# A change to a kernel

A Trainium2 kernel in Tile. Each change is traced through the code before it is run; then its result is given, and at the end why.

## The inputs

From the reference program:

~~~python
D_MODEL = 1024
BATCH = 1
SEQ = 256
DEPTH = 2
CTX_LEN = 256
GRID_W = 64
HEAD_DIM = 64
ROPE_BASE = 10000.0
Q_BLOCK = 128
EPS = 1e-6
N_MOD = 9
N_BRANCH = 4
BRANCH_W = D_MODEL // 2
A_Q_HEADS = BRANCH_W // HEAD_DIM
A_KV_HEADS = 2
A_GROUP = A_Q_HEADS // A_KV_HEADS
B_CH = BRANCH_W
CONV_W = 31
C_HEADS = BRANCH_W // (2 * HEAD_DIM)
C_V_DIM = 2 * HEAD_DIM
D_GROUPS = 4
D_GROUP_CH = BRANCH_W // D_GROUPS
D_FF = 256 * ((8 * D_MODEL // 3 + 255) // 256)
ATTN_SCALE = HEAD_DIM ** -0.5
IN_SIZES = (A_Q_HEADS * HEAD_DIM, A_KV_HEADS * HEAD_DIM, A_KV_HEADS * HEAD_DIM,
            2 * B_CH,
            C_HEADS * 2 * HEAD_DIM, C_HEADS * 2 * HEAD_DIM, C_HEADS * C_V_DIM,
            D_GROUPS * D_GROUP_CH,
            N_BRANCH * D_MODEL)
IN_COLS = sum(IN_SIZES)
kernel_name = 'hybrid_prefix_dit_block'
_drawn_inputs = setup_inputs
def setup_inputs(seed: int = 0) -> dict:
    key = jax.random.key(seed)
    ks = jax.random.split(key, 21)
    def nrm(k, shape, scale):
        return jax.random.normal(k, shape, jnp.float32) * scale
    return {
        'x': nrm(ks[0], (BATCH, SEQ, D_MODEL), 1.0),
        'c': nrm(ks[1], (BATCH, D_MODEL), 1.0),
        'ctx': nrm(ks[2], (BATCH, CTX_LEN, D_MODEL), 1.0),
        'c_ctx': nrm(ks[3], (D_MODEL,), 1.0),
        'ada_w': nrm(ks[4], (DEPTH, D_MODEL, N_MOD * D_MODEL), 0.5 * D_MODEL ** -0.5),
        'ada_b': nrm(ks[5], (DEPTH, N_MOD * D_MODEL), 0.01),
        'norm_g': 1.0 + nrm(ks[6], (DEPTH, 3, D_MODEL), 0.02),
        'ffn_w1': nrm(ks[7], (DEPTH, 2, D_MODEL, D_FF), D_MODEL ** -0.5),
        'ffn_w3': nrm(ks[8], (DEPTH, 2, D_MODEL, D_FF), D_MODEL ** -0.5),
        'ffn_w2': nrm(ks[9], (DEPTH, 2, D_FF, D_MODEL), D_FF ** -0.5),
        'w_in': nrm(ks[10], (DEPTH, D_MODEL, IN_COLS), D_MODEL ** -0.5),
        'qk_norm_a': 1.0 + nrm(ks[11], (DEPTH, 2, HEAD_DIM), 0.02),
        'conv_w': nrm(ks[12], (DEPTH, CONV_W, B_CH), CONV_W ** -0.5),
        'conv_b': nrm(ks[13], (DEPTH, B_CH), 0.01),
        'conv_ln_g': 1.0 + nrm(ks[14], (DEPTH, B_CH), 0.02),
        'conv_ln_b': nrm(ks[15], (DEPTH, B_CH), 0.01),
        'diff_lam': nrm(ks[16], (DEPTH, 4, HEAD_DIM), 0.1),
        'diff_subln_g': 1.0 + nrm(ks[17], (DEPTH, C_V_DIM), 0.02),
        'w_branch': nrm(ks[18], (DEPTH, N_BRANCH, BRANCH_W, D_MODEL), BRANCH_W ** -0.5),
        'w_out': nrm(ks[19], (DEPTH, D_MODEL, D_MODEL), D_MODEL ** -0.5),
        'final_g': 1.0 + nrm(ks[20], (D_MODEL,), 0.02),
    }
def setup_inputs(seed=0):
    import zlib
    import numpy as np
    out = dict(_drawn_inputs(seed))
    spreads = {}
    factors = {'ada_b': 3.831,
     'norm_g': 6.366,
     'qk_norm_a': 8.0,
     'conv_b': 30.493,
     'conv_ln_g': 31.728,
     'conv_ln_b': 60.013,
     'diff_lam': 3.535,
     'diff_subln_g': 27.154,
     'final_g': 8.793}
    for name, (base, spread) in spreads.items():
        noise = np.random.default_rng([zlib.crc32(name.encode()), seed]).standard_normal(out[name].shape)
        drawn = base * np.exp(spread * noise) if base else spread * noise
        out[name] = jnp.asarray(drawn.astype(out[name].dtype))
    for name, factor in factors.items():
        out[name] = (out[name] * factor).astype(out[name].dtype)
    return out
~~~

## The kernel

This version passes the check below. Parts that the changes do not touch are left out, as marked.

~~~python
import math
from contextlib import ExitStack, nullcontext
import numpy as np
import concourse.bacc as bacc
import concourse.bass as bass
import concourse.tile as tile
from concourse import mybir
from concourse.bass_utils import run_bass_kernel_spmd
F32 = mybir.dt.float32
F32R = mybir.dt.float32r
AF = mybir.ActivationFunctionType
ALU = mybir.AluOpType
AX = mybir.AxisListType
E = mybir.EngineType
PSUM = bass.MemoryType.PSUM
L, D, FF = 2, 1024, 2816
DB, FB = D // 128, FF // 128
T = 256
EPS = 1e-6
A_Q, A_K, A_V, B_A, B_G, C_Q, C_K, C_V, D_U, GATE = (
    0, 512, 640, 768, 1280, 1792, 2304, 2816, 3328, 3840)
TAPS = 31
PAD = 15
LAT, CTX, ALL = slice(0, T), slice(T, 2 * T), slice(0, 2 * T)
N_CHUNKS = L * ((2 * 3 * DB * FB + DB * 62 + 16 * DB + 64) // 8 + 72)
def a_cols(j):
    return np.concatenate([np.arange(64 * j, 64 * j + 64), np.arange(256 + 64 * j, 256 + 64 * j + 64)])
SMALL = {}
# ... lines 29 to 36 left out
N_SMALL = _at + 24
CONSTS = {}
# ... lines 39 to 43 left out
N_CONST = _at
EARLY = CONSTS["cos"][0]
def constants():
    out = np.zeros((128, N_CONST), np.float32)
    def put(name, a):
        o, w = CONSTS[name]
        out[:, o:o + w] = a
# ... lines 51 to 55 left out
    ang = np.tile(np.concatenate([row, row, col, col], axis=1).T, (2, 1))
# ... lines 57 to 70 left out
def lambda_init(l):
    return 0.8 - 0.6 * math.exp(-0.3 * l)
def spread(main, *sides):
    total, at = sum(c for c, _ in main), 0.0
    done = [0] * len(sides)
    for c, step in main:
        step()
        at += c
        for i, side in enumerate(sides):
            upto = min(len(side), int(len(side) * at / total + 1e-6))
            for f in side[done[i]:upto]:
                f()
            done[i] = upto
def stepped(steps, costs):
    return [(c, lambda: next(steps)) for c in costs]
class Chunk:
    def __init__(self, hi, lo):
        self.hi, self.lo = hi, lo
    def __getitem__(self, k):
        return self.hi[:, k], self.lo[:, k]
    def wide(self, k):
        return tuple(t[:, k:k + 4].rearrange("p a b -> p (a b)") for t in (self.hi, self.lo))
class Build:
    def __init__(self, nc, tc, es, d):
        self.nc, self.tc, self.d = nc, tc, d
        self.order = []
        self.after = self.region = None
        pool = lambda name, **kw: es.enter_context(tc.tile_pool(name=name, **kw))
        self.fix = pool("fix", bufs=1)
        self.wp = pool("wp", bufs=3)
        self.tmp = pool("tmp", bufs=2)
        self.ps = pool("ps", bufs=1, space=PSUM)
        self.dram = pool("dram", bufs=1, space=bass.MemoryType.DRAM)
        f = self.fix
        self.small = f.tile([128, N_SMALL], F32, name="small")
        self.const = f.tile([128, EARLY], F32, name="const")
        self.h = f.tile([128, DB, 2 * T], F32, name="h")
        self.nh = f.tile([128, DB, 2 * T], F32R, name="nh")
        self.nl = f.tile([128, DB, 2 * T], F32R, name="nl")
        self.st = f.tile([128, DB, 32], F32, name="st")
        self.mod = [f.tile([128, 72, 2], F32, name=f"mod{l}") for l in range(L)]
        self.lam = [f.tile([128, 4], F32, name=f"lam{l}") for l in range(L)]
        self.eps = f.tile([128, 1], F32, name="eps")
        self.zero = f.tile([128, 1], F32, name="zero")
    def sm(self, *key):
        o, w = SMALL[key if len(key) > 1 else key[0]]
        return self.small[:, o:o + w]
    def cst(self, name):
        o, w = CONSTS[name]
        return self.const[:, o:o + w] if o < EARLY else self.late[:, o - EARLY:o - EARLY + w]
    def temp(self, name, n=512):
        return self.tmp.tile([128, n], F32, tag="t", name=name, bufs=4)
    def held(self, name, n=512):
        return self.tmp.tile([128, n], F32, tag="held", name=name, bufs=2)
    def acc(self, name):
        return self.ps.tile([128, 512], F32, tag="acc", name=name, bufs=2)
    def pair(self, name):
        return self.ps.tile([128, 512], F32, tag="pair", name=name, bufs=2)
    def aux(self, name):
        return self.ps.tile([128, 512], F32, tag="aux", name=name, bufs=4)
    def raw(self, desc, pool=None, tag="raw", bufs=3, soon=True):
        i = len(self.order)
        self.order.append(desc)
        r = (pool or self.wp).tile([128, 1024], F32, tag=tag, name=f"{tag}{i}", bufs=bufs)
        with self.tc.high_priority() if soon else nullcontext():
            self.nc.sync.dma_start(out=r, in_=self.d["wst"][i])
        return r
    def cut(self, r, low="vector", pool=None, bufs=3, into=None):
        i = len(self.order)
        with self.tc.high_priority():
            if into is None:
                hi, lo = ((pool or self.wp).tile([128, 8, 128], F32R, tag=n, name=f"{n}{i}", bufs=bufs) for n in ("hi", "lo"))
            else:
                hi, lo = (into[:, c].rearrange("p (a b) -> p a b", a=8) for c in (0, 1))
            hv, lv = (t.rearrange("p a b -> p (a b)") for t in (hi, lo))
            self.nc.scalar.activation(out=hv, in_=r, func=AF.Copy)
            getattr(self.nc, low).tensor_tensor(out=lv, in0=r, in1=hv.bitcast(F32), op=ALU.subtract)
        return Chunk(hi, lo)
    def chunk(self, desc):
        return self.cut(self.raw(desc))
    def columns(self, name, idx, cols):
        return [(name, idx, np.arange(128 * k, 128 * k + 128), cols) for k in range(8)]
    def column(self, name, idx, cols):
        return self.chunk(self.columns(name, idx, cols))
    def mm3(self, out, w, x, start, stop):
        mm = self.nc.tensor.matmul
        mm(out, w[0], x[0], start=start, stop=False)
        mm(out, w[0], x[1], start=False, stop=False)
        mm(out, w[1], x[0], start=False, stop=stop)
    def split(self, hi, lo, src, scale=1.0):
        nc = self.nc
        nc.scalar.activation(out=hi, in_=src, func=AF.Copy, scale=scale)
        if scale == 1.0:
            nc.vector.tensor_tensor(out=lo, in0=src, in1=hi.bitcast(F32), op=ALU.subtract)
        else:
            nc.vector.scalar_tensor_tensor(out=lo, in0=src, scalar=scale, in1=hi.bitcast(F32), op0=ALU.mult,
                                           op1=ALU.subtract)
    def n(self, k, cols):
        return self.nh[:, k, cols], self.nl[:, k, cols]
    def start(self, pool):
# ... lines 171 to 175 left out
        raw, columns, banks = [], [], {}
        first = [(f"p{n}_{i}", f"ffn_w{n}", i) for i in (0, 1) for n in (1, 3)]
        groups = [range(a, b) for a, b in ((0, 1), (1, 2), (2, 4), (4, 6), (6, 8))]
        loaded = (1, 2, 3, 4, 4)
        for gi, group in enumerate(groups):
# ... lines 181 to 186 left out
            raw.append(pool.tile([128, DB, 256 * n], F32, name=f"adaraw{gi}"))
# ... lines 188 to 198 left out
        for cols in (LAT, CTX):
            q = pool.tile([128, DB, T], F32, tag="q", name=f"q{cols.start}", bufs=1)
# ... lines 201 to 235 left out
        c = pool.tile([128, 2, D], F32, tag="q", name="condrow", bufs=1)
        nc.sync.dma_start(out=c, in_=d["cond"])
        nc.scalar.activation(out=c, in_=c, func=AF.Silu)
        self.cond = self.dram.tile([128, 2, D], F32, name="cond", tag="cond", bufs=1)
        nc.sync.dma_start(out=self.cond, in_=c)
    def ada(self, l, m, pool):
        nc = self.nc
        raw, st = [], {}
        def load(k):
            raw.append(self.raw([("ada_w", (l,), np.arange(128 * k, 128 * k + 128),
                                  (m * D + 32 * g + (np.arange(DB) * 128)[:, None] + np.arange(32)[None, :]).ravel())
                                 for g in range(4)], pool, "adaraw", DB - 1, False))
        def step(k):
            if k == 0:
                st["ps"] = self.aux(f"ada{l}{m}")
            for g in range(4):
                nc.tensor.matmul(st["ps"][32 * g:32 * g + 32, 0:256], self.st[:, k, :], raw[k][:, 256 * g:256 * g + 256],
                                 start=k == 0, stop=k == DB - 1)
            if k == 0:
                load(DB - 1)
        def end():
            t = self.temp(f"adat{l}{m}", 256)
            nc.vector.transpose(out=t, in_=st["ps"][:, 0:256])
            self.modulated(l, m, t.rearrange("p (b r) -> p b r", r=32)[:, :, 0:2])
        for k in range(DB - 1):
            load(k)
        return [lambda k=k: step(k) for k in range(DB)], end
    def ada_rows(self, l, ms, cond, products):
        nc = self.nc
        nc.sync.dma_start(out=cond, in_=self.cond)
        def step(m, b):
            r = self.raw([("ada_w.T", (l,), m * D + 128 * b + np.arange(128), np.arange(D))])
            for s in range(2):
                nc.vector.scalar_tensor_tensor(out=products[:, s], in0=r, scalar=1.0, in1=cond[:, s], op0=ALU.mult,
                                               op1=ALU.mult, accum_out=self.mod[l][:, m * DB + b, s:s + 1])
            if b == DB - 1:
                self.modulated(l, m, self.mod[l][:, m * DB:(m + 1) * DB, :])
        return [lambda m=m, b=b: step(m, b) for m in ms for b in range(DB)]
    def modulated(self, l, m, x, blocks=slice(0, DB)):
        nc = self.nc
        n = blocks.stop - blocks.start
        v = self.mod[l][:, m * DB + blocks.start:m * DB + blocks.stop, :]
        wide = lambda a: a[:, blocks].unsqueeze(2).broadcast_to([128, n, 2])
        nc.vector.tensor_tensor(out=v, in0=x, in1=wide(self.sm("ada_b", l)[:, m * DB:(m + 1) * DB]), op=ALU.add)
        if m in (1, 4, 7):
            nc.vector.scalar_tensor_tensor(out=v, in0=v, scalar=1.0,
                                           in1=wide(self.sm("norm_g", l)[:, (m // 3) * DB:(m // 3 + 1) * DB]),
                                           op0=ALU.add, op1=ALU.mult)
        elif m in (2, 8):
            nc.vector.tensor_scalar(out=v, in0=v, scalar1=0.5, scalar2=None, op0=ALU.mult)
    def square(self, b, cols):
        nc = self.nc
        n = cols.stop - cols.start
        if b == 0:
            if cols.start == 0:
                self.ssum = self.held("ssum")
            nc.scalar.activation(out=self.ssum[:, cols], in_=self.h[:, b, cols], func=AF.Square)
            return lambda: None
        s = self.aux(f"sq{b}")
        nc.scalar.activation(out=s[:, 0:n], in_=self.h[:, b, cols], func=AF.Square)
        return lambda: nc.vector.tensor_tensor(out=self.ssum[:, cols], in0=self.ssum[:, cols], in1=s[:, 0:n], op=ALU.add)
    def rstd(self, x, n, count, name, heads=1):
        nc = self.nc
        ps = self.aux(f"{name}_ps")
# ... lines 300 to 303 left out
        r = self.tmp.tile([128, 8], F32, tag="rs", name=f"{name}_s", bufs=2)
        nc.vector.tensor_reduce(out=r[:, 0:m], in_=ps[:, 0:n].rearrange("p (m f) -> p m f", m=m), axis=AX.X, op=ALU.add)
        nc.scalar.activation(out=r[:, 0:m], in_=r[:, 0:m], func=AF.Sqrt, scale=1.0 / count, bias=self.eps)
        nc.vector.reciprocal(out=r[:, 0:m], in_=r[:, 0:m])
        w = self.tmp.tile([128, 512], F32, tag="rstd", name=f"{name}_w", bufs=1)
        nc.vector.tensor_copy(out=w[:, 0:n].rearrange("p (m f) -> p m f", m=m),
                              in_=r[:, 0:m].unsqueeze(2).broadcast_to([128, m, n // m]))
        def turn(ps=ps):
            for i in range(nt):
                nc.tensor.transpose(ps[:, 128 * i:128 * i + 128], w[:, 128 * i:128 * i + 128], self.cst("ident"))
            return ps[:, 0:n]
        return turn
    def norm_parts(self, l, which, s, r, pooled=()):
# ... lines 317 to 320 left out
        def mods(b):
            i = 3 * which * DB + b
            return md[:, i + DB, s:s + 1], md[:, i, s:s + 1]
        def start(b):
            t[b] = self.temp(f"nt{b}", T)
            scale, shift = mods(b)
            if b in pooled:
                nc.vector.tensor_tensor(out=t[b], in0=self.h[:, b, cols], in1=r, op=ALU.mult)
                nc.gpsimd.tensor_scalar(out=t[b], in0=t[b], scalar1=scale, scalar2=shift, op0=ALU.mult, op1=ALU.add)
            else:
                nc.vector.scalar_tensor_tensor(out=t[b], in0=self.h[:, b, cols], scalar=scale, in1=r, op0=ALU.mult,
                                               op1=ALU.mult)
        def high(b):
            if b in pooled:
                nc.scalar.activation(out=self.nh[:, b, cols], in_=t[b], func=AF.Copy)
            else:
                nc.scalar.activation(out=self.nh[:, b, cols], in_=t[b], func=AF.Identity, bias=mods(b)[1])
        def low(b):
            hi, lo = self.nh[:, b, cols], self.nl[:, b, cols]
            if b in pooled:
                nc.gpsimd.tensor_tensor(out=lo, in0=t[b], in1=hi.bitcast(F32), op=ALU.subtract)
            else:
                nc.vector.scalar_tensor_tensor(out=lo, in0=t[b], scalar=mods(b)[1], in1=hi.bitcast(F32), op0=ALU.add,
                                               op1=ALU.subtract)
        return start, high, low
    def norm(self, l, which, s, r):
        pooled = (3, 6)
        start, high, low = self.norm_parts(l, which, s, r, pooled)
        def step(i):
            if i - 2 in pooled:
                low(i - 2)
            if i < DB:
                start(i)
            if 0 <= i - 1 < DB:
                high(i - 1)
            if i >= 2 and i - 2 not in pooled:
                low(i - 2)
        return [lambda i=i: step(i) for i in range(DB + 2)]
    def norm_rstd(self, l, which, s):
        return self.rstd(self.ssum[:, (LAT, CTX)[s]], T, D, f"n{l}{which}{s}")
    def park(self, cols):
        self.parked = self.dram.tile([DB, 128, 512], F32, name="parked", tag="parked", bufs=1)
        for b in range(DB):
            self.nc.sync.dma_start(out=self.parked[b, :, cols], in_=self.h[:, b, cols])
    def project(self, l, m, b, block, n, x, w, h0=None, warm=False):
        p = self.acc(f"pr{l}{m}{b}")
        for k in range(n):
            self.mm3(p[:, 0:w], block(b, k), [t[:, 0:w] for t in x(k)], k == 0, k == n - 1)
            if k == n - 1:
                self.epilogue(l, m, b, p, slice(0, w), h0)()
                if warm:
                    t = self.tmp.tile([128, 1], F32, tag="warm", name="warm", bufs=1)
                    self.nc.scalar.activation(out=t, in_=self.ssum[:, 0:1], func=AF.Sqrt)
            if k % 8 == 7 or k == n - 1:
                yield
    def epilogue(self, l, m, b, p, cols, h0=None):
        h = self.h[:, b]
        for s, c in enumerate((LAT, CTX)):
            if cols.start <= c.start < cols.stop:
                self.nc.vector.scalar_tensor_tensor(out=h[:, c], in0=p[:, c], scalar=self.mod[l][:, m * DB + b, s:s + 1],
                                                    in1=(h if h0 is None else h0)[:, c], op0=ALU.mult, op1=ALU.add)
        return self.square(b, cols)
    def close(self, l, m, last, block, n, x, w, h0s, closing, fill=(), fill_end=None, early=0):
        l2, which, first = closing
        two = lambda i: (self.acc, self.pair) if i < 2 else (self.aux, self.aux)
        banks = {b: [p(f"{n}{l}{m}{b}") for p, n in zip(two(i), ("pr", "prc"))] for i, b in enumerate(reversed(last))}
        def product(s, b, k):
            c = (LAT, CTX)[s]
            self.mm3(banks[b][s][:, c], block(b, k), [t[:, c] for t in x(k)], k == 0, k == n - 1)
# ... lines 390 to 394 left out
        for b, k in todo:
            block(b, k)
        raws = [self.raw(c) for c in first]
        self.region = self.tc.manual_schedule(engines={E.PE, E.DVE, E.Activation, E.Pool})
        self.region.__enter__()
        self.first = []
        split = lambda i, low="vector": self.first.append(self.cut(raws[i], low))
        for b, k in todo:
            product(0, b, k)
            if k == n - 1:
                self.epilogue(l, m, b, banks[b][0], LAT, h0s.get(b))()
                if w == T:
                    split(len(self.first), "gpsimd")
        beside = [lambda a=a: product(1, *a) for a in todo] if w > T else list(fill)
        for f in beside[:4]:
# ... lines 410 to 413 left out
        if w == T:
            split(2, "gpsimd")
        elif not early:
            split(0, "gpsimd")
        r = turn()
        for f in beside[8:]:
# ... lines 420 to 423 left out
            def end(b):
                adds[b] = self.epilogue(l, m, b, banks[b][1], CTX, h0s.get(b))
# ... lines 426 to 436 left out
        if not early:
            split(1)
        split(2, "gpsimd")
        self.after = self.context(l2, which)
    def context(self, l, which):
        turn = []
        def norm():
            for f in self.norm(l, which, 1, turn[0]()):
                f()
        return [lambda: turn.append(self.norm_rstd(l, which, 1)), norm]
    def halves(self, banks, widths):
        alone = not self.after
        for part in (LAT, CTX):
            todo = [(i, k) for i, n in enumerate(widths) if n >= part.stop for k in range(DB)]
            for i, k in sorted(todo, key=lambda x: x[1]) if alone else todo:
                self.mm3(banks[i][:, part], self.first[i][k], self.n(k, part), k == 0, k == DB - 1)
                if part is LAT and (i, k) in ((0, 7), (1, 2)) and self.after:
                    self.after.pop(0)()
        self.region.__exit__(None, None, None)
    def ffn_first(self, l, j):
        return [self.columns(n, (l, j), np.arange(128 * i, 128 * i + 128))
                for n, i in (("ffn_w1", 0), ("ffn_w3", 0), ("ffn_w1", 1))]
    def ffn(self, l, j, streams, rounds, closing):
# ... lines 460 to 462 left out
        with self.tc.tile_pool(name=f"ffn{l}{j}", bufs=1) as pool:
            gh = pool.tile([128, FB, w], F32R, name="gh")
            gl = pool.tile([128, FB, w], F32R, name="gl")
            spare = lambda i, name, dt: pool.tile([128, 2, D], dt, tag=f"spare{i}", name=name, bufs=1)
# ... lines 467 to 473 left out
            def column(name, i, key, bank):
                if key in early:
                    return early[key]
                wk = self.column(name, (l, j), np.arange(128 * i, 128 * i + 128))
                p = bank(key)
                for k in range(DB):
                    self.mm3(p[:, cols], wk[k], self.n(k, cols), k == 0, k == DB - 1)
                return p
            def up(i):
                p1 = column("ffn_w1", i, f"p1_{i}", self.acc)
                yield
                p3 = column("ffn_w3", i, f"p3_{i}", self.pair)
                s = self.temp(f"s{i}")
                nc.scalar.activation(out=s[:, cols], in_=p1[:, cols], func=AF.Silu)
                nc.vector.tensor_tensor(out=s[:, cols], in0=s[:, cols], in1=p3[:, cols], op=ALU.mult)
                self.split(gh[:, i, cols], gl[:, i, cols], s[:, cols])
                yield
            def block(m, k):
                c, r = divmod(m * FB + k, 8)
                if c not in chunks:
                    raw = self.raw([("ffn_w2", (l, j), np.arange(128 * k, 128 * k + 128),
                                     np.arange(128 * b, 128 * b + 128)) for b, k in todo[8 * c:8 * c + 8]])
                    at = c - (DB * FB // 8 - 5) if closing else -1
                    chunks[c] = self.cut(raw, into=spare(at, f"w2_{c}", F32R) if at in (0, 1) else None)
                return chunks[c][r]
# ... lines 499 to 502 left out
            main += [s for b in range(last) for s in stepped(down(b), (8, 8, 6))]
            spread(main[:8])
            if l == j == 0:
                self.lambdas()
            spread(main[8:-3], self.ada_rows(*rounds, spare(0, "cond", F32), spare(1, "prods", F32)) if rounds else ())
            spread(main[-3:])
            if closing:
                self.close(l, m, (DB - 2, DB - 1), block, FB, lambda k: (gh[:, k], gl[:, k]), w, {}, closing, early=4)
    def lambdas(self):
        nc = self.nc
        raw, prod = self.temp("lamraw", 512), self.temp("lamprod", 256)
# ... lines 514 to 517 left out
        for l, lam in enumerate(self.lam):
            init = lambda_init(l)
            nc.vector.tensor_reduce(out=lam[:, 0:2], in_=pv[:, 2 * l:2 * l + 2], axis=AX.X, op=ALU.add)
            nc.scalar.activation(out=lam[:, 0:2], in_=lam[:, 0:2], func=AF.Exp)
            nc.vector.tensor_tensor(out=lam[:, 2:3], in0=lam[:, 1:2], in1=lam[:, 0:1], op=ALU.subtract)
            nc.vector.tensor_scalar(out=lam[:, 2:3], in0=lam[:, 2:3], scalar1=-init, scalar2=None, op0=ALU.add)
            nc.vector.tensor_scalar(out=lam[:, 3:4], in0=self.sm("sub_g", l), scalar1=1.0 - init, scalar2=None,
                                    op0=ALU.mult)
    def mixing_first(self, l):
        return [self.columns("w_in", (l,), np.arange(c, c + 128)) for c in (A_K, A_V, B_G)]
    def mixing(self, l, closing):
        nc = self.nc
        S = 2 if l == 0 else 1
# ... lines 531 to 533 left out
        with self.tc.tile_pool(name=f"mix{l}", bufs=2) as mp:
            tl = lambda tag, name, bufs, shape=(128, 512), dt=F32: mp.tile(list(shape), dt, tag=tag, name=name,
                                                                            bufs=bufs)
            early = {"ak": self.pair("ak"), "av": self.pair("av"), "bg0": self.acc("bg0")}
            self.late = mp.tile([128, N_CONST - EARLY], F32, name="late", bufs=1)
# ... lines 539 to 543 left out
            def y_tiles(br, i):
                if (br, i) not in y:
                    y[br, i] = (tl("yh", f"yh{br}{i}", 8, (128, w), F32R), tl("yl", f"yl{br}{i}", 8, (128, w), F32R))
                return y[br, i]
            def win(base, n, name, columns=None):
                if name in early:
                    return early[name]
                wk = self.column("w_in", (l,), np.arange(base, base + 128) if columns is None else columns)
                p = self.acc(name)
                for k in range(DB):
                    self.mm3(p[:, 0:n], wk[k], self.n(k, slice(0, n)), k == 0, k == DB - 1)
                return p
            cw = tl("cw", "cw", 1, (128, 4, TAPS))
            nc.vector.tensor_scalar(out=cw, in0=self.sm("conv_w", l).rearrange("p (i k) -> p i k", k=TAPS),
                                    scalar1=0.5, scalar2=None, op0=ALU.mult)
            conv_out = [tl(f"cv{i}", f"cv{i}", 1, (128, S, T)) for i in range(4)]
            pads, half = {}, {}
            def b_gate(i):
                p = win(B_G + 128 * i, w, f"bg{i}")
                half[i] = self.temp(f"bth{i}")
                nc.scalar.activation(out=half[i][:, 0:w], in_=p[:, 0:w], func=AF.Tanh, scale=0.5)
            def b_value(i):
                p = win(B_A + 128 * i, w, f"ba{i}")
                yp = tl("yp", f"yp{i}", 2, (128, S, T + 2 * PAD))
                nc.gpsimd.memset(yp[:, :, 0:PAD], 0.0)
                nc.gpsimd.memset(yp[:, :, PAD + T:], 0.0)
                nc.vector.scalar_tensor_tensor(out=yp[:, :, PAD:PAD + T],
                                               in0=half[i][:, 0:w].rearrange("p (s t) -> p s t", t=T), scalar=1.0,
                                               in1=p[:, 0:w].rearrange("p (s t) -> p s t", t=T),
                                               op0=ALU.add, op1=ALU.mult)
                pads[i] = yp
            def taps(i, k0, k1):
                o, yp = conv_out[i], pads[i]
                for k in range(k0, k1):
                    x, wk = yp[:, :, k:k + T], cw[:, i, k:k + 1]
                    if k == 0:
                        (nc.gpsimd if i == 1 else nc.vector).tensor_scalar(out=o, in0=x, scalar1=wk, scalar2=self.sm("conv_b", l)[:, i:i + 1],
                                                op0=ALU.mult, op1=ALU.add)
                    elif i == 1:
                        q = tl("tap", f"tap{k}", 1, (128, S, T))
                        nc.gpsimd.tensor_scalar(out=q, in0=x, scalar1=wk, scalar2=self.zero, op0=ALU.mult,
                                                op1=ALU.add)
                        nc.gpsimd.tensor_tensor(out=o, in0=o, in1=q, op=ALU.add)
                    else:
                        nc.vector.scalar_tensor_tensor(out=o, in0=x, scalar=wk, in1=o, op0=ALU.mult, op1=ALU.add)
            cn = {}
            def conv_mean():
                o = [t.rearrange("p s t -> p (s t)") for t in conv_out]
                s = self.temp("cs")
                nc.vector.tensor_tensor(out=s[:, 0:w], in0=o[0], in1=o[1], op=ALU.add)
                for i in (2, 3):
                    nc.vector.tensor_tensor(out=s[:, 0:w], in0=s[:, 0:w], in1=o[i], op=ALU.add)
                ps = self.aux("cmean")
                nc.tensor.matmul(ps[:, 0:w], self.cst("ones"), s[:, 0:w], start=True, stop=True)
                s2 = self.held("cs2")
                for i in range(4):
                    nc.vector.scalar_tensor_tensor(out=o[i], in0=ps[:, 0:w], scalar=-1.0 / 512, in1=o[i],
                                                   op0=ALU.mult, op1=ALU.add)
                    if i == 0:
                        nc.scalar.activation(out=s2[:, 0:w], in_=o[i], func=AF.Square)
                    else:
                        q = self.temp(f"csq{i}")
                        nc.scalar.activation(out=q[:, 0:w], in_=o[i], func=AF.Square)
                        nc.vector.tensor_tensor(out=s2[:, 0:w], in0=s2[:, 0:w], in1=q[:, 0:w], op=ALU.add)
                cn["s2"] = s2
            def conv_rstd():
                cn["r"] = self.rstd(cn["s2"][:, 0:w], w, 512, f"cln{l}")
            def conv_turn():
                cn["r"] = cn["r"]()
            def conv_norm(i):
                o = conv_out[i].rearrange("p s t -> p (s t)")
                nc.vector.tensor_tensor(out=o, in0=o, in1=cn["r"], op=ALU.mult)
                nc.gpsimd.tensor_scalar(out=o, in0=o, scalar1=self.sm("ln_g", l)[:, i:i + 1],
                                        scalar2=self.sm("ln_b", l)[:, i:i + 1], op0=ALU.mult, op1=ALU.add)
                t = self.temp(f"cth{i}")
                nc.scalar.activation(out=t[:, 0:w], in_=o, func=AF.Tanh, scale=0.5)
                nc.vector.scalar_tensor_tensor(out=o, in0=t[:, 0:w], scalar=1.0, in1=o, op0=ALU.add, op1=ALU.mult)
                yh, yl = y_tiles(1, i)
                self.split(yh, yl, o, 0.5)
            fsd, fab = {}, {}
            def f_columns(g):
                p = win(D_U + 128 * g, w, f"du{g}")
                u = self.temp(f"u{g}")
                nc.scalar.activation(out=u[:, 0:w], in_=p[:, 0:w], func=AF.Copy)
                uv = u[:, 0:w].rearrange("p (s e t) -> p s e t", e=2, t=128)
                sd = tl("e", f"sd{g}", 4, (128, S, 2, 128))
                nc.vector.tensor_tensor(out=sd[:, :, 0], in0=uv[:, :, 0], in1=uv[:, :, 1], op=ALU.add)
                nc.vector.tensor_tensor(out=sd[:, :, 1], in0=uv[:, :, 0], in1=uv[:, :, 1], op=ALU.subtract)
                fsd[g] = sd
            def f_channels(g):
                for s in range(S):
                    q = self.aux(f"fa{g}{s}")
                    for e in range(2):
                        nc.tensor.matmul(q[:, 256 * e:256 * e + 256], fsd[g][:, s, e], self.cst("chan"), start=True,
                                         stop=True)
                    a = tl("pt", f"ab{g}{s}", 4, (128, 2, 2, 128))
                    nc.scalar.activation(out=a.rearrange("p e c f -> p (e c f)"), in_=q, func=AF.Copy)
                    fab[g, s] = a
            def f_tokens(g):
                o = self.aux(f"fo{g}")
                for s in range(S):
                    for e, (cn_, sn_) in enumerate((("ce", "se"), ("co", "so"))):
                        v = o[:, 256 * s + 128 * e:256 * s + 128 * e + 128]
                        nc.tensor.matmul(v, fab[g, s][:, e, 0], self.cst(cn_), start=True, stop=False)
                        nc.tensor.matmul(v, fab[g, s][:, e, 1], self.cst(sn_), start=False, stop=True)
                yh, yl = y_tiles(3, g)
                src = o[:, 0:w].rearrange("p (s e r) -> p s r e", s=S, e=2)
                form = lambda a: a.rearrange("p (s r e) -> p s r e", s=S, e=2)
                self.split(form(yh), form(yl), src)
            def rope(t):
                rot = self.temp("rot", T)
                nc.vector.stream_shuffle(out=rot, in_=t[:, LAT], mask=[(i + 16) % 32 for i in range(32)])
                nc.vector.tensor_tensor(out=t[:, LAT], in0=t[:, LAT], in1=self.cst("cos"), op=ALU.mult)
                nc.vector.tensor_tensor(out=rot, in0=rot, in1=self.cst("sin"), op=ALU.mult)
                nc.vector.tensor_tensor(out=t[:, LAT], in0=t[:, LAT], in1=rot, op=ALU.add)
            HALF = ((slice(0, 64), slice(64, 128)), (slice(64, 128), slice(0, 64)))
            def stack_q(t, n, name):
                out = []
                for a, (own, other) in enumerate(HALF):
                    sq = tl("sq", f"{name}{a}", 4, (128, w), F32R)
                    nc.scalar.activation(out=sq[own, 0:n], in_=t[own, 0:n], func=AF.Copy)
                    nc.vector.tensor_tensor(out=sq[other, 0:n], in0=t[own, 0:n], in1=sq[own, 0:n].bitcast(F32),
                                            op=ALU.subtract)
                    out.append(sq)
                return out
            def stack_k(t, name):
                out = []
                for a, (own, other) in enumerate(HALF):
                    kh = tl("kk", f"{name}h{a}", 6, (128, 512), F32R)
                    kl = tl("kk", f"{name}l{a}", 6, (128, 512), F32R)
                    for dst in (own, other):
                        nc.scalar.activation(out=kh[dst], in_=t[own], func=AF.Copy)
                    nc.vector.tensor_tensor(out=kl[own], in0=t[own], in1=kh[own].bitcast(F32), op=ALU.subtract)
                    nc.vector.tensor_copy(out=kl[other], in_=kl[own].bitcast(F32))
                    out.append((kh, kl))
                return out
            def qk_normed(p, n, g, name):
                t, s = self.held(f"{name}t"), self.temp(f"{name}s")
                nc.scalar.activation(out=t[:, 0:n], in_=p[:, 0:n], func=AF.Copy)
                nc.scalar.activation(out=s[:, 0:n], in_=p[:, 0:n], func=AF.Square)
                turn = self.rstd(s[:, 0:n], n, 64, name, 2)
                def finish():
                    nc.vector.scalar_tensor_tensor(out=t[:, 0:n], in0=t[:, 0:n], scalar=g, in1=turn(), op0=ALU.mult,
                                                   op1=ALU.mult)
                    rope(t)
                    return t
                return finish
            def scores(sq, kt, qt, name):
                keys = ALL if qt < 2 else CTX
                nk = keys.stop - keys.start
                qs = slice(128 * qt, 128 * qt + 128)
                p = self.aux(f"s{name}")
                nc.tensor.matmul(p[:, 0:nk], sq[:, qs], kt[0][:, keys], start=True, stop=False)
                nc.tensor.matmul(p[:, 0:nk], sq[:, qs], kt[1][:, keys], start=False, stop=True)
                st = tl("stat", f"st{name}", 4, (128, 2))
                nc.vector.tensor_reduce(out=st[:, 0:1], in_=p[:, 0:nk], axis=AX.X, op=ALU.max, negate=True)
                e = tl("e", f"e{name}", 4)
                nc.scalar.activation(out=e[:, 0:nk], in_=p[:, 0:nk], func=AF.Exp, bias=st[:, 0:1],
                                     accum_out=st[:, 1:2])
                nc.vector.reciprocal(out=st[:, 1:2], in_=st[:, 1:2])
                return e, st, nk
            def scaled(e, nk, by):
                nc.vector.tensor_scalar(out=e[:, 0:nk], in0=e[:, 0:nk], scalar1=by, scalar2=None, op0=ALU.mult)
            def turned(e, nk, name):
                p = self.aux(f"tp{name}")
                for k in range(nk // 128):
                    nc.tensor.transpose(p[:, 128 * k:128 * k + 128], e[:, 128 * k:128 * k + 128], self.cst("ident"))
                t = tl("pt", f"pt{name}", 4)
                nc.scalar.activation(out=t[:, 0:nk], in_=p[:, 0:nk], func=AF.Copy)
                return t
            va = tl("va", "va", 1, (128, 4, 128))
            qg = tl("qg", "qg", 1, (128, 1))
            nc.vector.tensor_scalar(out=qg, in0=self.sm("qk_g", l)[:, 0:1], scalar1=0.125, scalar2=None, op0=ALU.mult)
            ak, aq, ae, at = [], {}, {}, {}
            def a_k():
                turn = qk_normed(win(A_K, 512, "ak"), 512, self.sm("qk_g", l)[:, 1:2], f"ak{l}")
                return lambda: ak.extend(stack_k(turn(), "ak"))
            def a_v():
                p = win(A_V, 512, "av")
                t = self.temp("avt")
                nc.scalar.activation(out=t, in_=p, func=AF.Copy)
                tp = self.aux("avp")
                for k in range(4):
                    nc.tensor.transpose(tp[:, 128 * k:128 * k + 128], t[:, 128 * k:128 * k + 128], self.cst("ident"))
                nc.scalar.activation(out=va.rearrange("p a b -> p (a b)"), in_=tp, func=AF.Copy)
            def a_q(j):
                aq[j] = qk_normed(win(None, w, f"aq{j}", a_cols(j)), w, qg, f"aq{l}{j}")
            def a_q_turn(j):
                aq[j] = stack_q(aq[j](), w, f"aq{j}")
            def a_scores(j, qt):
                for a in range(2):
                    e, st, nk = scores(aq[j][a], ak[a], qt, f"a{j}{qt}{a}")
                    scaled(e, nk, st[:, 1:2])
                    ae[j, qt, a] = e, nk
            def a_turn(j, qt):
                at[j, qt] = [turned(*ae[j, qt, a], f"a{j}{qt}{a}") for a in range(2)]
            def a_values(j, qt):
                yh, yl = y_tiles(0, j)
                o = self.aux(f"ao{j}{qt}")
                n, k0 = (4, 0) if qt < 2 else (2, 2)
                for k in range(n):
                    for a in range(2):
                        nc.tensor.matmul(o[64 * a:64 * a + 64, 0:128], va[:, k0 + k, 64 * a:64 * a + 64],
                                         at[j, qt][a][:, 128 * k:128 * k + 128], start=k == 0, stop=k == n - 1)
                qs = slice(128 * qt, 128 * qt + 128)
                self.split(yh[:, qs], yl[:, qs], o[:, 0:128])
            vc = tl("vc", "vc", 1, (128, 4, 512))
            lam = self.lam[l]
            cvp, cq, ck, ce, ct, co, cr = [], {}, {}, {}, {}, {}, {}
            def c_v(k2):
# ... lines 754 to 764 left out
                if k2 == DB - 2:
                    for t in range(4):
                        nc.scalar.activation(out=vc[:, t], in_=cvp[t], func=AF.Copy)
            def c_q(h):
                p = win(C_Q + 128 * h, w, f"cq{h}")
                t = self.held(f"cqt{h}")
                nc.scalar.activation(out=t[:, 0:w], in_=p[:, 0:w], func=AF.Copy, scale=0.125)
                rope(t)
                cq[h] = stack_q(t, w, f"cq{h}")
            def c_k(h):
                p = win(C_K + 128 * h, 512, f"ck{h}")
                t = self.held(f"ckt{h}")
                nc.scalar.activation(out=t, in_=p, func=AF.Copy)
                rope(t)
                ck[h] = stack_k(t, f"ck{h}")
            def c_scores(h, qt):
                e0, s0, nk = scores(cq[h][0], ck[h][0], qt, f"c{h}{qt}0")
                e1, s1, nk = scores(cq[h][1], ck[h][1], qt, f"c{h}{qt}1")
                nc.vector.tensor_tensor(out=s1[:, 1:2], in0=s1[:, 1:2], in1=lam[:, 2:3], op=ALU.mult)
                scaled(e1, nk, s1[:, 1:2])
                nc.vector.scalar_tensor_tensor(out=e0[:, 0:nk], in0=e0[:, 0:nk], scalar=s0[:, 1:2], in1=e1[:, 0:nk],
                                               op0=ALU.mult, op1=ALU.add)
                ce[h, qt] = e0, nk
            def c_turn(h, qt):
                ct[h, qt] = turned(*ce[h, qt], f"c{h}{qt}")
            def c_values(h, qt):
                s = qt // 2
                if qt == 0:
                    co[h] = self.held(f"oc{h}")
                oc = co[h]
                n, k0 = (4, 0) if s == 0 else (2, 2)
                o = self.aux(f"co{h}{qt}")
                for k in range(n):
                    nc.tensor.matmul(o[:, 0:128], vc[:, k0 + k, 128 * h:128 * h + 128],
                                     ct[h, qt][:, 128 * k:128 * k + 128], start=k == 0, stop=k == n - 1)
                nc.scalar.activation(out=oc[:, 128 * qt:128 * qt + 128], in_=o[:, 0:128], func=AF.Copy)
            def c_norm(h, qt):
                if qt == 2 * S - 1:
                    oc, q = co[h], self.temp(f"oq{h}")
                    nc.scalar.activation(out=q[:, 0:w], in_=oc[:, 0:w], func=AF.Square)
                    cr[h] = self.rstd(q[:, 0:w], w, 128, f"cs{l}{h}")
            def c_out(h, qt):
                if qt == 2 * S - 1:
                    oc = co[h][:, 0:w]
                    nc.vector.scalar_tensor_tensor(out=oc, in0=oc, scalar=lam[:, 3:4], in1=cr[h](), op0=ALU.mult,
                                                   op1=ALU.mult)
                    self.split(*y_tiles(2, h), oc)
            gates = {}
            def gate(br, m):
                p = win(GATE + br * D + 128 * m, w, f"g{br}{m}")
                gates[br, m] = tl("gate", f"gt{br}{m}", 3, (128, w))
                nc.scalar.activation(out=gates[br, m], in_=p[:, 0:w], func=AF.Tanh, scale=0.5)
            def branch(br, m2, first):
                rows = (lambda k: a_cols(k)) if br == 0 else (lambda k: np.arange(128 * k, 128 * k + 128))
                ch = self.chunk([("w_branch", (l, br), rows(k), np.arange(128 * m, 128 * m + 128))
                                 for m in (m2, m2 + 1) for k in range(4)])
                for m in (m2, m2 + 1):
                    p = self.pair(f"b{br}{m}")
                    for k in range(4):
                        self.mm3(p[:, 0:w], ch[(m - m2) * 4 + k], y[br, k], k == 0, k == 3)
                    t = z[m] if first else self.temp(f"bt{br}{m}", w)
                    nc.vector.scalar_tensor_tensor(out=t, in0=gates[br, m], scalar=1.0, in1=p[:, 0:w], op0=ALU.add,
                                                   op1=ALU.mult)
                    if not first:
                        nc.gpsimd.tensor_tensor(out=z[m], in0=t, in1=z[m], op=ALU.add)
            def finish(ms):
                for m in ms:
                    self.split(self.nh[:, m, cols], self.nl[:, m, cols], z[m], 0.5)
            def merge(br, first=False, last=False):
                out = [(8, lambda m=m: gate(br, m)) for m in range(3)]
                for m2 in range(0, DB, 2):
                    out.append((8, lambda m2=m2: branch(br, m2, first)))
                    out += [(8, lambda m=m: gate(br, m)) for m in (m2 + 3, m2 + 4) if m < DB]
                    if last and m2 >= 4:
                        out.append((0, lambda m2=m2: finish(range(6) if m2 == 4 else (m2, m2 + 1))))
                return out
            h0, columns = {}, {}
            last = tuple(range(DB - 1 - S, DB))
            def block(b, k):
                if b not in columns:
                    columns[b] = self.column("w_out", (l,), np.arange(128 * b, 128 * b + 128))
                return columns[b][k]
            def fetch(b):
                h0[b] = tl("pt", f"h0{b}", 4)
                nc.sync.dma_start(out=h0[b][:, cols], in_=self.parked[b, :, cols])
            mixed = lambda k: (self.nh[:, k], self.nl[:, k])
            def out_proj(b):
                fetch(b)
                next(self.project(l, 5, b, block, DB, mixed, w, h0[b], b == DB - len(last) - 1))
            pairs = [(j, qt) for j in range(4) for qt in range(2 * S)]
            n = len(pairs)
            def lagged(stages, extra):
                side = []
                lag = max(d for d, _ in stages)
                for i in range(n + lag):
                    side += extra.get(i, [])
                    for d, f in stages:
                        if 0 <= i - d < n:
                            side.append(lambda f=f, a=pairs[i - d]: f(*a))
                return side
            per = 2 * S
            side_a = lagged([(0, a_scores), (1, a_turn), (2, a_values)],
                            {per * j - d: [lambda f=f, j=j: f(j)] for j in range(1, 4) for d, f in ((2, a_q), (1, a_q_turn))})
            side_c = lagged([(0, c_scores), (1, c_turn), (3, c_out), (2, c_values), (2, c_norm)],
                            {per * h - 1: [lambda h=h: c_q(h), lambda h=h: c_k(h)] for h in range(1, 4)})
            conv = [lambda i=i, k=k: taps(i, k, min(k + 3, TAPS)) for i in range(4) for k in range(0, TAPS, 3)]
            nconv = len(conv) // 4
            conv_tail = [conv_mean, conv_rstd, conv_turn] + [lambda i=i: conv_norm(i) for i in range(4)]
            turn = a_k()
            a_v()
            b_gate(0)
            b_value(0)
            turn()
            for k in range(0, DB, 2):
                c_v(k)
            a_q(0)
            b_gate(1)
            a_q_turn(0)
            b_value(1)
            def four(g):
                return [(8, lambda: f_columns(g)), (8, lambda: f_columns(g + 1)), (8 * S, lambda: f_channels(g)),
                        (4 * S, lambda: f_tokens(g)), (8 * S, lambda: f_channels(g + 1)),
                        (4 * S, lambda: f_tokens(g + 1))]
            spread([(8, lambda: c_q(0)), (8, lambda: c_k(0)), (8, lambda: b_gate(2)), (8, lambda: b_value(2))]
                   + four(0), side_a, conv[:2 * nconv])
            spread(merge(0, first=True) + [(8, lambda: b_gate(3)), (8, lambda: b_value(3))] + four(2) + merge(3),
                   side_c, conv[2 * nconv:3 * nconv], [lambda: None] * (3 * nconv) + conv[3 * nconv:])
            spread(merge(2), conv_tail)
            spread(merge(1, last=True) + [(8, lambda b=b: out_proj(b)) for b in range(last[0])])
            fill, fill_end = self.ada(1, 8, mp) if l == 1 else ((), None)
            for f in fill[:1]:
                f()
            for b in last:
                fetch(b)
            self.close(l, 5, last, block, DB, mixed, w, h0, closing, fill[1:], fill_end)
    def run(self):
        nc = self.nc
        self.region = self.tc.manual_schedule(engines={E.PE, E.DVE, E.Activation, E.Pool, E.SP})
        self.region.__enter__()
        with self.tc.tile_pool(name="first", bufs=1) as pool:
            self.start(pool)
        self.region.__exit__(None, None, None)
        self.ffn(0, 0, (0, 1), (0, range(2, 9)), (0, 1, self.mixing_first(0)))
        self.mixing(0, (0, 2, self.ffn_first(0, 1)))
        self.ffn(0, 1, (0, 1), (1, range(4)), (1, 0, self.ffn_first(1, 0)))
        self.ffn(1, 0, (0, 1), (1, range(4, 8)), (1, 1, self.mixing_first(1)))
        self.mixing(1, (1, 2, self.ffn_first(1, 1)))
        self.ffn(1, 1, (0,), (), None)
        gain = self.sm("final_g")
        pooled = (0, 1)
        for b in pooled:
            h = self.h[:, b, LAT]
            nc.gpsimd.tensor_scalar(out=h, in0=h, scalar1=gain[:, b:b + 1], scalar2=self.zero, op0=ALU.mult, op1=ALU.add)
        turn = self.rstd(self.ssum[:, LAT], T, D, "final")
        r = turn()
        copy = self.temp("final_r", T)
        nc.scalar.activation(out=copy, in_=turn(self.aux("final2")), func=AF.Copy)
        for b in range(DB):
            h = self.h[:, b, LAT]
            if b in pooled:
                nc.gpsimd.tensor_tensor(out=h, in0=h, in1=copy, op=ALU.mult)
            else:
                nc.vector.scalar_tensor_tensor(out=h, in0=h, scalar=gain[:, b:b + 1], in1=r, op0=ALU.mult,
# ... lines 928 to 930 left out
def small_params(a):
    out = np.zeros((128, N_SMALL), np.float32)
    def put(key, v):
        o, w = SMALL[key]
        out[:, o:o + w] = v
    fm = lambda v: v.reshape(-1, 128).T
    for l in range(L):
        put(("ada_b", l), fm(a["ada_b"][l]))
        put(("norm_g", l), fm(a["norm_g"][l].reshape(-1)))
        put(("conv_w", l), a["conv_w"][l].reshape(TAPS, 4, 128).transpose(2, 1, 0).reshape(128, -1))
        put(("conv_b", l), fm(a["conv_b"][l]))
        put(("ln_g", l), fm(a["conv_ln_g"][l]))
        put(("ln_b", l), fm(a["conv_ln_b"][l]))
# ... lines 944 to 948 left out
def kernel(**inputs):
# ... lines 950 to 959 left out
    d = {n: nc.dram_tensor(n, v.shape, F32, kind="ExternalInput").ap() for n, v in arrays.items()}
    d["wst"] = nc.dram_tensor("wst", (N_CHUNKS, 128, 1024), F32, kind="ExternalInput").ap()
    d["out"] = nc.dram_tensor("out", (128, 8, T), F32, kind="ExternalOutput").ap()
# ... lines 963 to 968 left out
        at = 0
# ... lines 970 to 982 left out
~~~

## The check

Each version is built for the chip and then run in the instruction-level simulator with its race detector on. The run must end, and the outputs must be finite and agree with the reference within bounds. A version can fail by a data race, a semaphore race, a deadlock, NaN or inf, wrong values, a read of memory that it has not written, or a refusal by the build. The simulator fills memory that was never written with NaN and refuses most reads of bytes that still belong to an earlier tile. Tile gives a tile its slot at its first write; tiles of one tag take their slots in the order in which the code first writes them, while other ready work may be reordered; a deadlock over slots is found when the kernel is built.

## Change 1, to the kernel above

~~~diff
--- before.py
+++ after.py
@@ -577,13 +577,8 @@
                 for k in range(k0, k1):
                     x, wk = yp[:, :, k:k + T], cw[:, i, k:k + 1]
                     if k == 0:
-                        (nc.gpsimd if i == 1 else nc.vector).tensor_scalar(out=o, in0=x, scalar1=wk, scalar2=self.sm("conv_b", l)[:, i:i + 1],
+                        nc.vector.tensor_scalar(out=o, in0=x, scalar1=wk, scalar2=self.sm("conv_b", l)[:, i:i + 1],
                                                 op0=ALU.mult, op1=ALU.add)
-                    elif i == 1:
-                        q = tl("tap", f"tap{k}", 1, (128, S, T))
-                        nc.gpsimd.tensor_scalar(out=q, in0=x, scalar1=wk, scalar2=self.zero, op0=ALU.mult,
-                                                op1=ALU.add)
-                        nc.gpsimd.tensor_tensor(out=o, in0=o, in1=q, op=ALU.add)
                     else:
                         nc.vector.scalar_tensor_tensor(out=o, in0=x, scalar=wk, in1=o, op0=ALU.mult, op1=ALU.add)
             cn = {}
@@ -626,7 +621,7 @@
                 u = self.temp(f"u{g}")
                 nc.scalar.activation(out=u[:, 0:w], in_=p[:, 0:w], func=AF.Copy)
                 uv = u[:, 0:w].rearrange("p (s e t) -> p s e t", e=2, t=128)
-                sd = tl("e", f"sd{g}", 4, (128, S, 2, 128))
+                sd = tl("e", f"sd{g}", 5, (128, S, 2, 128))
                 nc.vector.tensor_tensor(out=sd[:, :, 0], in0=uv[:, :, 0], in1=uv[:, :, 1], op=ALU.add)
                 nc.vector.tensor_tensor(out=sd[:, :, 1], in0=uv[:, :, 0], in1=uv[:, :, 1], op=ALU.subtract)
                 fsd[g] = sd
@@ -697,13 +692,13 @@
                 nc.tensor.matmul(p[:, 0:nk], sq[:, qs], kt[1][:, keys], start=False, stop=True)
                 st = tl("stat", f"st{name}", 4, (128, 2))
                 nc.vector.tensor_reduce(out=st[:, 0:1], in_=p[:, 0:nk], axis=AX.X, op=ALU.max, negate=True)
-                e = tl("e", f"e{name}", 4)
+                e = tl("e", f"e{name}", 5)
                 nc.scalar.activation(out=e[:, 0:nk], in_=p[:, 0:nk], func=AF.Exp, bias=st[:, 0:1],
                                      accum_out=st[:, 1:2])
                 nc.vector.reciprocal(out=st[:, 1:2], in_=st[:, 1:2])
                 return e, st, nk
             def scaled(e, nk, by):
-                nc.vector.tensor_scalar(out=e[:, 0:nk], in0=e[:, 0:nk], scalar1=by, scalar2=None, op0=ALU.mult)
+                nc.scalar.activation(out=e[:, 0:nk], in_=e[:, 0:nk], func=AF.Copy, scale=by)
             def turned(e, nk, name):
                 p = self.aux(f"tp{name}")
                 for k in range(nk // 128):
@@ -882,14 +877,16 @@
             a_q_turn(0)
             b_value(1)
             def four(g):
-                return [(8, lambda: f_columns(g)), (8, lambda: f_columns(g + 1)), (8 * S, lambda: f_channels(g)),
-                        (4 * S, lambda: f_tokens(g)), (8 * S, lambda: f_channels(g + 1)),
-                        (4 * S, lambda: f_tokens(g + 1))]
-            spread([(8, lambda: c_q(0)), (8, lambda: c_k(0)), (8, lambda: b_gate(2)), (8, lambda: b_value(2))]
-                   + four(0), side_a, conv[:2 * nconv])
-            spread(merge(0, first=True) + [(8, lambda: b_gate(3)), (8, lambda: b_value(3))] + four(2) + merge(3),
-                   side_c, conv[2 * nconv:3 * nconv], [lambda: None] * (3 * nconv) + conv[3 * nconv:])
-            spread(merge(2), conv_tail)
+                return [(8, lambda: f_columns(g)), (8, lambda: f_columns(g + 1)), (3, lambda: f_channels(g)),
+                        (3, lambda: f_tokens(g)), (3, lambda: f_channels(g + 1)), (3, lambda: f_tokens(g + 1))]
+            def b_block(i):
+                return [(8, lambda: b_gate(i)), (8, lambda: b_value(i))]
+            first = merge(3, first=True)
+            at1, at2 = 2 * nconv + 2, 3 * nconv
+            spread(four(0) + four(2) + first[:6] + b_block(2) + first[6:] + [(8, lambda: c_q(0)), (8, lambda: c_k(0))],
+                   side_a, conv[:at1])
+            spread(b_block(3) + merge(0), side_c, conv[at1:at2])
+            spread(merge(2), conv[at2:] + conv_tail)
             spread(merge(1, last=True) + [(8, lambda b=b: out_proj(b)) for b in range(last[0])])
             fill, fill_end = self.ada(1, 8, mp) if l == 1 else ((), None)
             for f in fill[:1]:
~~~

### Trace

1. Hunks in order.
 - `taps`: the GpSimd arm for `i == 1` goes, and tag `tap` with it. All taps go to VectorE on `conv_out[i]`, `pads[i]`, `cw`.
 - `f_columns`: tag `e` goes from bufs 4 to 5.
 - `scores`: tag `e` goes from 4 to 5.
 - `scaled`: a VectorE multiply becomes a ScalarE Copy with `scale=by`, in place on an `e` tile.
 - `four`: `f_channels` and `f_tokens` now cost 3 each (were 8·S and 4·S).
 - The three `spread` calls are rearranged. Branch 3 merges first; `four(0)` and `four(2)` both run beside `side_a`; `c_q(0)`, `c_k(0)` go last; conv steps are cut at `at1 = 2*nconv + 2` and `at2 = 3*nconv`. This touches the order in tags `e`, `pt`, `aux`, `yh/yl`, `yp`, `kk`, `sq`, `held`, `gate`.

2. Taps. For `i == 1`, `scalar_tensor_tensor(... op0=ALU.mult, op1=ALU.add)` computes x·wk + o, the same sum as the removed pair. `conv_out[1]` gets its first write at k = 0 on VectorE. The operands are those of the other channels, so this closes.

3. `scaled`. `by` is `st[:, 1:2]`, written by `nc.vector.reciprocal` (and for c by the `lam` multiply) before the call. The Trainium skill's ScalarE page lets scale be an immediate or a `[128,1]` per-partition operand. The Exp that filled `e` is tracked by Tile as a dependency. Nothing fails here.

4. Space. For S = 2, `e` gains 2048 bytes and `tap` loses 2·256·4 = 2048, net 0. For S = 1, `tap` was 1024 bytes, so the net is +1024. The whole sum cannot be formed from the printed lines; the growth is small.

5. Conv order. `len(conv)` is 44, `nconv` 11, `at1` 24, `at2` 33. Main cost of the first spread: 28 + 28 + 96 (8 gates, 4 branches) + 16 + 16 = 184. `b_value(2)` ends at cost 28+28+48+16 = 120; before it, int(24·112/184) = 14 conv steps are done, so `yp0` has had its 11 steps. Step 22, the first on `pads[2]`, comes at cost 176. `b_value(3)` follows all steps on `yp1`. Taps of 3 lie in the third spread, ahead of `conv_mean`. No KeyError and no stuck `yp` slot.

6. Readers of `y`. `merge(3, first=True)` branches come after all four `f_tokens`. `merge(0)` comes after `side_a`, `merge(2)` after `side_c`, `merge(1)` after `conv_tail`. Eight `yh` slots: y3 and y0 in the first spread, y2 takes y3's, y1 takes y0's. `z[m]` is written by branch 3 before any add. The order holds.

7. `kk`, 6 slots, has `ak` (4) and then `ck[0]` (4). `c_k(0)` starts at cost 176: for S = 2, int(54·176/184) = 51 of 54 side steps are done, and the remaining three are a turn and two values, so every `a_scores` precedes it. `sq` then holds aq3 and cq0, 4 of 4. That is enough.

8. Do `pt` (4 slots) and `aux` (4) still interleave safely now that costs are 3? S = 2, 54 side steps; write S = a_scores, T = a_turn, V = a_values. Counts int(54c/184) at c = 8, 16, 19, 22, 25, 28, 36, 44, 47, 50, 53, 56 are 2, 4, 5, 6, 7, 8, 10, 12, 13, 14, 15, 16. Code order: col0 S0 S1 col1 T0 aq1 ch0 S2 tok0 T1 ch1 V0 tok1 aqt1 col2 S3 T2 col3 V1 S4 ch2 T3 tok2 V2 ch3 S5 tok3 T4.
 - At ch1, `pt` holds at0 and at1 (2 each), so `ab1` waits. V0 comes before tok1; `aux` holds aq1's rstd bank, two `fa1` banks and `ao0`, 4 of 4. V0 runs and frees at0.
 - At T3, `ab2` and at2 fill `pt`; tok2 reads the complete `ab2` and frees it.
 - In `e`, sd1 is a sixth tile behind sd0 and four score tiles; T0 frees two without needing sd1. `e41` is freed by ch2.
 Layer 0 passes through.

9. S = 1, layer 1. n = 8, `per` = 2, extras at i = 0..5, so `side_a` has 24 + 6 = 30 steps: aq1, S0, aqt1, S1, T0, aq2, S2, T1, V0, aqt2, and so on. Main cost is still 184, because the new costs do not depend on S. Counts int(30c/184):
 - c = 8: 1; 16: 2; 19: 3; 22: 3; 25: 4; 28: 4; 36: 5; 44: 7; 47: 7 (7.66); 50: 8 (8.15); 53: 8 (8.64); 56: 9 (9.13).
 Code order: col0 aq1 col1 S0 ch0 aqt1 tok0 ch1 S1 tok1 col2 T0 col3 aq2 S2 ch2 tok2 **T1 ch3 tok3 V0**.

10. `pt` along that order. T0 writes two tiles through `t = tl("pt", f"pt{name}", 4)`; their reader is V0. ch2 writes `ab2` (third slot), tok2 frees it. T1 writes two more: at0 and at1 hold all four. ch3 then wants `a = tl("pt", f"ab{g}{s}", 4, ...)`, a fifth tile. Who frees a slot? at0 is read only by V0, at1 only by V1.

11. Can V0 run early? It writes `o = self.aux(f"ao{j}{qt}")`. Tiles of one tag get their first write in code order, and the `aux` order here is `fa30`, `fo3`, `ao00`. The first write of `fo3` is `nc.tensor.matmul(v, fab[g, s][:, e, 0], ...)`, which reads `ab3`. So `ab3` waits for a `pt` slot, the slot waits for V0, V0's `ao00` waits for `fo3`'s first write, and `fo3` waits for `ab3`. The cycle closes whatever number of `aux` banks is free; reordering other ready work cannot break it, since every link is a slot, a data dependency or tag order.

12. Was the cycle present before? Old S = 1 main cost was 72. ch0 came after 20 side steps (T4 last, at3 and at4 live), and three steps, beginning with V3, lay between ch0 and tok0. V3's `ao` thus preceded `fo0`. The cost of 3 removes that gap: at c = 53 the count stays 8.

13. Remaining: `gate` (3 slots) and `held` keep readers ahead of reuse in the printed order. Parts of `c_v` and `close` are left out and have no bearing on the cycle.

14. Ranking: only the layer 1 cycle among `ab3`, at0, `ao00` and `fo3` fails, on every schedule, as tags `pt` and `aux` are exhausted or ordered. The forecast is a slot deadlock reported while the kernel is built, before any value is computed.

Verdict before the run: it deadlocks (chance of passing: 5 in 100).

### Result

The version deadlocked.

~~~text
DeadlockException: Deadlock detected!
Tile adaraw511_17496 (needed by I-17497, InstDMACopy from kernel.py::136) is waiting for a slot of tag 'adaraw' of pool 'mix1' (bufs=7); all of that tag's slots are held by adaraw504_17477, adaraw505_17479, adaraw506_17481, adaraw507_17483, adaraw508_17485, adaraw509_17487, adaraw510_17489.
Tile ab30_14219 (needed by I-14220, InstActivation from kernel.py::635) is waiting for a slot of tag 'pt' of pool 'mix1' (bufs=4); all of that tag's slots are held by pta000_14072, pta001_14079, pta010_14207, pta011_14214.
Tile gt33_14521 (needed by I-14522, InstActivation from kernel.py::811) is waiting for a slot of tag 'gate' of pool 'mix1' (bufs=3); all of that tag's slots are held by gt30_14277, gt31_14327, gt32_14381.
Tile bg2_14600 (needed by I-14601, InstMatmult from kernel.py::157) is waiting for a slot of tag 'acc' of pool 'ps' (bufs=2); all of that tag's slots are held by g33_14496, g34_14550.
Tile hi447_14715 (needed by I-14717, InstActivation from kernel.py::146) is waiting for a slot of tag 'hi' of pool 'wp' (bufs=3); all of that tag's slots are held by hi441_14413, hi445_14596, hi446_14659.
Tile raw449_14879 (needed by I-14880, InstDMACopy from kernel.py::136) is waiting for a slot of tag 'raw' of pool 'wp' (bufs=3); all of that tag's slots are held by raw446_14713, raw447_14764, raw448_14829.
If the tiles on a line above must be live at the same time, raise bufs= for their tag or give some of them another tag.
  line 960, in kernel: with tile.TileContext(nc) as tc, ExitStack() as es:
~~~

## Trying a fix

Steps 9 to 11 found it: in layer 1, `ab30_14219` lacks a `pt` slot while `pta000`, `pta001`, `pta010` and `pta011` hold all four, before `a_values` can free the first pair. The repair must put each pair's values ahead of the next pair's turn.

~~~diff
--- before.py
+++ after.py
@@ -859,5 +859,5 @@
                 return side
             per = 2 * S
-            side_a = lagged([(0, a_scores), (1, a_turn), (2, a_values)],
+            side_a = lagged([(0, a_scores), (2, a_values), (1, a_turn)],
                             {per * j - d: [lambda f=f, j=j: f(j)] for j in range(1, 4) for d, f in ((2, a_q), (1, a_q_turn))})
             side_c = lagged([(0, c_scores), (1, c_turn), (3, c_out), (2, c_values), (2, c_norm)],
~~~

V0 then precedes `f_channels(3)` and T1, so `fo3` no longer stands before `ao00`. Only two turned tiles stay live; with `ab` that makes three of four `pt` slots in layer 1 and four in layer 0. No space is added. New risk: each turn releases its `e` tiles one step later. In layer 0 `sd3` becomes the sixth tile and waits for T2, which needs nothing of it. A fault hidden in the later merges remains possible. Chance of passing: 85 in 100.

The patched version passed the check.

The pass confirms that the swapped order breaks the slot cycle for the check, and that no further fault in the later merges stopped it; the patched version was not run on a chip. The cause says "must put each pair's values ahead of the next pair's turn". That is one way: V0 anywhere before `f_tokens(3)` would also break the cycle. The patch keeps every line of the change. It gives up only the turn's earlier place before the values. The try says that each turn releases its `e` tiles one step later; that holds from T1 on, while T0 keeps its place, since no values come before it.

## Why change 1 failed

The deciding rule comes from the check: tiles of one tag are first written in code order. Because of it `ao00` cannot pass `fo3`, although its own inputs are ready. Before the change, layer 1 was protected by the cost of 8 for channels within a main cost of only 72: int(30·48/72) = 20 and int(30·56/72) = 23, so three side steps, V3 first, lay between `f_channels(0)` and `f_tokens(0)`, so the values that free `pt` came ahead of the Fourier output in tag `aux`.

On a chip. The build stops while the instructions are being ordered, so no program exists and nothing reaches a chip.

The trace in hindsight. The trace's forecast was right, and steps 9 to 11 decided it. One step is false: step 5 says "Step 22, the first on `pads[2]`, comes at cost 176". After cost 176 the count is int(24·176/184) = 22, so `conv[22]` first runs after `c_k(0)`, at 184; the conclusion there stands. The first result bears out step 8's claim that layer 0 gets through, since the deadlock is in `mix1`. Step 11's link through `fo3` and `ao00` is not named in the message, but the pass of the patched version, which moves V0 ahead of `f_channels(3)`, agrees with it. The swap also moves T1 behind `f_tokens(3)`, so the pass does not test the link through `aux` alone. Step 13 gave no count for `gate` and `held`. The `gate` line in the message was a consequence: the patched version leaves that tag at 3 slots and passes.

To carry over. When side work is spread by cost between main steps, recount the interleaving for each layer's own S, and check at each allocation from a full tag whether the step that frees a slot must first write a tile that stands, in its own tag's order, behind a tile whose first write depends on that allocation.
